# A change to a kernel

A Trainium2 kernel in raw Bass. Each change is traced through the code before it is run; then its result is given, and at the end why.

## The inputs

From the reference program:

~~~python
D_MODEL = 1024
BATCH = 1
SEQ = 256
DEPTH = 2
DEC_BATCH = 8
DEC_SEQ = 1
PAST_LEN = 2048
PAGE_SIZE = 128
N_EVEN = (DEPTH + 1) // 2
N_ODD = DEPTH // 2
ALPHA = (2 * DEPTH) ** 0.25
BETA = (8 * DEPTH) ** -0.25
LN_EPS = 1e-5
MIX_WIDTH = D_MODEL
A_HEADS = 4
A_DK = 128
A_DV = 128
A_WIDTH = A_HEADS * A_DV
A_CHUNK = 64
B_WIDTH = MIX_WIDTH - A_WIDTH
POOL_SIZES = (2, 4, 8, 16)
B_GROUPS = len(POOL_SIZES)
B_GW = B_WIDTH // B_GROUPS
POOL_CTX = max(POOL_SIZES) - 1
IN_A_WIDTH = 2 * A_HEADS * A_DK + 2 * A_WIDTH + B_WIDTH
C_HEADS = 16
C_KV_HEADS = 2
C_GROUP = C_HEADS // C_KV_HEADS
C_HD = 64
WINDOW = 128
C_SCALE = C_HD ** -0.5
IN_C_WIDTH = (C_HEADS + 2 * C_KV_HEADS) * C_HD
N_MEM = 256
M_HEADS = 4
M_HD = D_MODEL // M_HEADS
M_SCALE = M_HD ** -0.5
PEER_HEADS = 8
N_KEYS = 128
N_EXPERTS = N_KEYS * N_KEYS
PEER_DQ = 256
PEER_TOPK = 16
PEER_BLOCK = 128
kernel_name = 'hybrid_hgrn2_pool_swa_peer_step'
F32 = jnp.float32
~~~

The reference program's inputs, by name, type and shape:

~~~text
x_prompt: float32 [1, 256, 1024]
x_sample: float32 [8, 1, 1024]
mem_prompt: float32 [1, 256, 1024]
state_hgrn: float32 [1, 8, 4, 128, 128]
state_pool: float32 [1, 8, 15, 512]
cache_swa_k: float32 [1, 8, 128, 2, 64]
cache_swa_v: float32 [1, 8, 128, 2, 64]
cache_mem_k: float32 [2, 8, 256, 4, 256]
cache_mem_v: float32 [2, 8, 256, 4, 256]
w_in_a: float32 [1, 1024, 2560]
hgrn_gamma: float32 [2, 512]
hgrn_norm_g: float32 [1, 512]
pool_w: float32 [1, 4, 128, 128]
pool_scale: float32 [1, 512]
w_out_a: float32 [1, 1024, 1024]
w_in_c: float32 [1, 1024, 1280]
attn_sinks: float32 [1, 16]
w_out_c: float32 [1, 1024, 1024]
mem_wq: float32 [2, 1024, 1024]
mem_wkv: float32 [2, 1024, 2048]
mem_wo: float32 [2, 1024, 1024]
peer_wq: float32 [2, 1024, 2048]
peer_subkeys: float32 [2, 8, 2, 128, 128]
peer_u: float32 [2, 16384, 1024]
peer_v: float32 [2, 16384, 1024]
ln_g: float32 [2, 3, 1024]
ln_b: float32 [2, 3, 1024]
~~~

## The kernel

This version passes the check below. Parts that the changes do not touch are left out, as marked.

~~~python
from contextlib import ExitStack
import concourse.bass as bass
from concourse import mybir
F32 = mybir.dt.float32
F32R = mybir.dt.float32r
F16 = mybir.dt.float16
U32 = mybir.dt.uint32
ALU = mybir.AluOpType
ACT = mybir.ActivationFunctionType
AX = mybir.AxisListType.X
P = 128
D = 1024
DC = D // P
TP = 256
TS = 8
T = TP + TS
TX = T + 2
# ... lines 18 to 22 left out
CHUNK = 64
LEVELS = tuple(1 << i for i in range(6))
# ... lines 25 to 28 left out
HD = 64
# ... lines 30 to 33 left out
TOPK = 16
NKEYS = 128
LOWEST = -3.0e38
SLOTS = 4
HC = DC // 2
# ... lines 39 to 46 left out
        step = Step(nc, io, top)
        for layer in range(LAYERS):
# ... lines 49 to 61 left out
class Step:
    def __init__(self, nc, io, top):
        self.nc, self.io = nc, io
        self.sb = lambda name, shape, dt=F32, ctx=top: ctx.enter_context(nc.sbuf_tensor(name, shape, dt))
        self.ring, self.ring_lo = self.pair("slab_ring", [P, SLOTS, D], "slab_ring_lo", [P, SLOTS, DC, P])
# ... lines 67 to 83 left out
        self.v_split = nc.alloc_semaphore("v_half_slab_split")
# ... lines 85 to 95 left out
        for layer in range(LAYERS):
# ... lines 97 to 105 left out
    def pair(self, name, shape, name_r, shape_r, ctx=None):
        address = (self.nc.sbuf_base + 31) // 32 * 32
        one = self.sb(name, shape, ctx=ctx) if ctx else self.sb(name, shape)
        return one, self.nc.alloc_sbuf_tensor_at(name_r, shape_r, F32R, offset=address)
    def place_later_operand(self):
        if self.later is None:
            address = (self.nc.sbuf_base - 4 * 2 * DC * TX) // 32 * 32
# ... lines 113 to 121 left out
    def sem(self, name):
        s = self.nc.alloc_semaphore(name)
        self.layer_sems.append(s)
        return s
# ... lines 126 to 130 left out
        sem = {"vector": self.vector_done, "scalar": self.scalar_done, "gpsimd": self.gpsimd_done}[name]
# ... lines 132 to 138 left out
    def slot_free(self, sp, n):
# ... lines 140 to 144 left out
        else:
            sp.wait_ge(self.u_product if kind == "u" else self.v_split, 2 * (k + 1))
# ... lines 147 to 152 left out
    def wait_slab(self, engine, n):
        engine.wait_ge(self.slab_ready[n % SLOTS], 16 * (n // SLOTS + 1))
    def slab(self, n):
        return self.ring[:, n % SLOTS, :].rearrange("p (c m) -> p c m", c=DC)
# ... lines 157 to 181 left out
def split_high(step, act, n):
    nc, k = step.nc, step.split_number[n]
    step.wait_slab(act, n)
    for g in range(2):
# ... lines 186 to 191 left out
        nc.scalar.activation(step.slab_hi[:, (k + 1) % 2, cs], step.slab(n)[:, cs], ACT.Copy).then_inc(step.slab_hi_ready, 1)
def split_low(step, engine, n, halves):
    nc, k = step.nc, step.split_number[n]
    for g in halves:
        cs = slice(g * HC, (g + 1) * HC)
        engine.wait_ge(step.slab_hi_ready, 2 * k + g + 1)
        (nc.gpsimd if engine is nc.gpsimd else nc.vector).tensor_tensor(
            step.ring_lo[:, n % SLOTS, cs], step.slab(n)[:, cs], step.slab_hi[:, (k + 1) % 2, cs].bitcast(F32),
            ALU.subtract).then_inc(step.slab_lo_ready[g], 1)
def slabs_split(step, pool, n, halves=(0,)):
    for g in halves:
        pool.wait_ge(step.slab_lo_ready[g], step.split_number[n] + 1)
def product(step, pe, n, bank, s_part=None, operand=None, width=T, between=None):
    nc, k = step.nc, step.split_number[n]
    xh, xl = operand or step.operand
    wh, wl = step.slab_hi[:, (k + 1) % 2], step.ring_lo[:, n % SLOTS]
    out = step.ps[:, bank, 0:width]
    for c in range(DC):
        if c % HC == 0:
            pe.wait_ge(step.slab_lo_ready[c // HC], k + 1)
# ... lines 212 to 215 left out
        last = nc.tensor.matmul(out, wl[:, c, :], xh[:, c, :], start=False, stop=(c == DC - 1))
# ... lines 217 to 223 left out
class Fold:
    def __init__(self, step, layer, which, count, room, split=0):
        self.step, self.layer, self.which, self.count, self.split = step, layer, which, count, split
        self.base = step.used
# ... lines 228 to 250 left out
        self.read = step.sem(f"query_chunk_read_{tag}")
        self.corrected = step.sem(f"query_chunk_corrected_{tag}")
    bank = staticmethod(lambda k: (k + 3) % QUERY_BANKS)
# ... lines 254 to 258 left out
        step, nc = self.step, self.step.nc
# ... lines 260 to 281 left out
    def scalar(self, act, result, scale, after):
        step, nc = self.step, self.step.nc
        hi = step.operand[0]
        if not self.split:
            split_high(step, act, self.base)
        for c in range(DC):
            nc.scalar.activation(hi[:, c, :], step.mixed[:, c, :], ACT.Copy).then_inc(self.mixed_hi, 1)
# ... lines 289 to 334 left out
    def vector(self, dve, result, scale, after):
        step, nc = self.step, self.step.nc
        hi, lo = step.operand
        for c in range(DC):
            dve.wait_ge(self.mixed_hi, c + 1)
            nc.vector.tensor_tensor(lo[:, c, :], step.mixed[:, c, :], hi[:, c, :].bitcast(F32),
                                    ALU.subtract).then_inc(self.mixed_lo, 1)
# ... lines 342 to 348 left out
        scaled = lambda j: (dve.wait_ge(self.scaled_hi, j + 1),
                            nc.vector.scalar_tensor_tensor(out=step.later[:, 1, j, 0:T], in0=step.x[:, j, :], scalar=self.g(j),
                                                           in1=step.later[:, 0, j, 0:T].bitcast(F32), op0=ALU.mult,
                                                           op1=ALU.subtract).then_inc(self.scaled_lo, 1))
# ... lines 353 to 364 left out
        for j in range(DC):
            nc.vector.tensor_tensor(step.x[:, j, :], step.x[:, j, :], mean, ALU.subtract).then_inc(self.centred, 1)
# ... lines 367 to 396 left out
        step, nc = self.step, self.step.nc
# ... lines 398 to 437 left out
def out_and_peer_query(step, layer, big, qT, keys, keys_ready):
    nc, io = step.nc, step.io
    NQ = 2 * PH
    L = f"_{layer}"
    flat = big[:].rearrange("p n t -> p (n t)")
    fold = Fold(step, layer, 1, NQ, flat)
    step.rstd = flat[:, 16 * T:17 * T]
    xh, xl = step.operand
    result = lambda k: qT[:, k, :]
    with nc.Block(f"out_cross_{layer}", no_gpsimd_drain=True) as block:
# ... lines 448 to 451 left out
        def _(sp):
            for j in range(DC + NQ):
                step.load_until(sp, fold.base + j + 1 + SLOTS)
                if j == DC:
                    sp.dma_start(keys, io["subkeys"][layer]).then_inc(keys_ready, 16)
# ... lines 457 to 486 left out
        self.step, self.base, self.mem, self.bank_of = step, base, mem, bank
        self.values_T = None
        self.read = step.sem(f"memory_chunk_copied{layer}")
# ... lines 490 to 507 left out
        step, nc = self.step, self.step.nc
# ... lines 509 to 516 left out
        step, nc = self.step, self.step.nc
# ... lines 518 to 521 left out
def hgrn_pool_mixer(step, layer):
    nc, io, ps = step.nc, step.io, step.ps
    H4 = HEADS_A
    NP, NS = H4 * TP, H4 * TS
    base = step.used
    with ExitStack() as ctx:
        def sb(name, shape, c=ctx, dt=F32):
            return step.sb(name, shape, dt, ctx=c)
# ... lines 530 to 550 left out
        rows = sb("sample_value_key_rows", [NS, 2, P])
# ... lines 552 to 554 left out
        NB = 3
# ... lines 556 to 572 left out
        def difference(dve, i):
            if i >= NB:
                dve.wait_ge(s_pd, 2 + i - NB + 1)
            half = LEVELS[i]
            c = cum[:].rearrange("p (n t) -> p n t", t=2 * half)
            nc.vector.tensor_tensor(lev[:, i % NB, :].rearrange("p (n t) -> p n t", t=2 * half), c,
                                    c[:, :, half - 1:half].to_broadcast([P, NP // (2 * half), 2 * half]),
                                    ALU.subtract).then_inc(s_dif, 1)
# ... lines 581 to 596 left out
        memory = MemoryProducts(step, layer, base + 20, (mem_hi, mem_lo), 4)
        memory.values_T = values_T
        with ExitStack() as c1, nc.Block("mixer_in", no_gpsimd_drain=True) as block:
# ... lines 600 to 646 left out
            def _(pe):
                def first_product():
                    wh, wl = step.slab_hi[:, 1], step.ring_lo[:, base % SLOTS]
                    out = ps[:, 0, 0:T]
                    for c in range(DC):
                        if c % HC == 0:
                            pe.wait_ge(x_split, c // HC + 1)
                            pe.wait_ge(step.slab_hi_ready, c // HC + 1)
                        nc.tensor.matmul(out, wh[:, c, :], xh[:, c, :], start=(c == 0), stop=False)
                    for c in range(DC):
                        if c % HC == 0:
                            pe.wait_ge(x_low, c // HC + 1)
                        nc.tensor.matmul(out, wh[:, c, :], xl[:, c, :], start=False, stop=False)
                    for c in range(DC):
                        if c % HC == 0:
                            pe.wait_ge(step.slab_lo_ready[c // HC], 1)
# ... lines 663 to 721 left out
            def _(dve):
                link = lambda ins, wait=True: step.link(dve, "vector", ins, wait)
                for g, cs in enumerate(x_halves):
                    dve.wait_ge(x_split, g + 1)
                    nc.vector.tensor_tensor(xl[:, cs], step.x[:, cs], xh[:, cs].bitcast(F32), ALU.subtract).then_inc(x_low, 1)
# ... lines 727 to 730 left out
                nc.vector.tensor_tensor(lbt[:, 1:3, :], gam[:], lbt[:, 0:1, :].to_broadcast([P, 2, H4]),
                                        ALU.subtract).then_inc(s_low, 1)
# ... lines 733 to 738 left out
                def level_mask(i):
                    half = (LEVELS + (CHUNK,))[i]
# ... lines 741 to 745 left out
                def decays(n):
# ... lines 747 to 755 left out
                    elif n == H4 + 1:
# ... lines 757 to 759 left out
                        nc.vector.tensor_tensor(chunks(kd), ends, chunks(cum), ALU.subtract).then_inc(s_kd, 1)
# ... lines 761 to 791 left out
        base = step.used
        with ExitStack() as c1, nc.Block("mixer_attention", no_gpsimd_drain=True) as block:
# ... lines 794 to 972 left out
            def _(act):
# ... lines 974 to 982 left out
                nc.scalar.activation(rows[:].rearrange("p w f -> p (w f)"), ps[0:NS, 6, 0:2 * P], ACT.Copy).then_inc(s_row, 1)
# ... lines 984 to 1024 left out
            def _(pool):
# ... lines 1026 to 1045 left out
                src, skipped, first = u_ext, 0, 0
                for g in range(H4):
# ... lines 1048 to 1053 left out
                    nc.gpsimd.tensor_tensor(dst[:, g - without:, first:], src[:, g - skipped:, first:],
                                            src[:, g - skipped:, first - shift:W - shift], ALU.add).then_inc(s_win, 1)
# ... lines 1056 to 1059 left out
                nc.gpsimd.tensor_tensor(pooled[:, :, 0:TP], pooled[:, :, 0:TP], u_ext[:, :, CTX:],
                                        ALU.subtract).then_inc(s_pool, 1)
# ... lines 1062 to 1066 left out
            def _(dve):
                link = lambda ins, wait=True: step.link(dve, "vector", ins, wait)
                def masked(n, bank, mask):
# ... lines 1070 to 1076 left out
                    half = CHUNK if n == 1 else LEVELS[n - 2]
# ... lines 1078 to 1098 left out
                def sample_windows():
# ... lines 1100 to 1103 left out
                    nc.vector.tensor_tensor(pooled[:, :, TP:T], sums[:], s_ext[:, :, :, CTX],
                                            ALU.subtract).then_inc(s_pool, 1)
# ... lines 1106 to 1111 left out
                first = tiles(kd)[:, :, 0, :]
                nc.vector.tensor_tensor(first, first, end_of[:, :, 1].to_broadcast([P, 2 * H4, CHUNK]), ALU.mult).then_inc(s_sc, 1)
# ... lines 1114 to 1152 left out
def window_mixer(step, layer):
    nc, io, ps = step.nc, step.io, step.ps
    base = step.used
    with ExitStack() as ctx:
        def sb(name, shape, c=ctx, dt=F32):
            return step.sb(name, shape, dt, ctx=c)
# ... lines 1159 to 1176 left out
        with nc.Block("window_in", no_gpsimd_drain=True) as block:
# ... lines 1178 to 1205 left out
            def _(act):
                split_high(step, act, base + 1)
                for j in range(12):
                    split_high(step, act, base + j + 2)
                    if j >= 8:
                        cs = slice(2 * (j - 8), 2 * (j - 7))
# ... lines 1212 to 1222 left out
        base = step.used
        with ExitStack() as c1, nc.Block("window_prompt", no_gpsimd_drain=True) as block:
            NB = 3
            sc = sb("scores", [P, NB, 3 * P], c1)
            pt = sb("probabilities_T", [P, 2, 3 * P], c1)
            neg = sb("negative_maxima", [P, NB, 2], c1)
            den = sb("denominators", [P, NB, 2], c1)
            esk = sb("sink_terms", [P, NB, 2], c1)
# ... lines 1231 to 1242 left out
            memory.values_T = sb("memory_values_T1", [P, 2, NMEM], c1)
            QK = ((0, P), (P, 3 * P))
            @block.gpsimd
            def _(pool):
# ... lines 1247 to 1251 left out
                for e in range(2):
                    rows = slice(e * HD, (e + 1) * HD)
                    for kv in range(KV):
                        own = bass.AP(own_q, 40 * kv + 4 * e, [own_q[:].ap[0], [128, TS // 2], [80, 2], [1, 4]])
                        nc.gpsimd.tensor_copy(own[rows], step.q[rows, 4 * kv:4 * kv + 4, TP:T].rearrange(
# ... lines 1257 to 1271 left out
            def _(pe):
                def scores(h):
                    e, j, kv = h % 2, h // 2, h // (HEADS_C // KV)
                    rows = slice(e * HD, (e + 1) * HD)
                    if h >= 2:
                        pe.wait_ge(s_mk, h - 1)
                    nc.tensor.matmul(ps[:, h % 2, 0:P], step.q[rows, j, 0:P], kT[rows, kv, 0:P], start=True, stop=True)
                    nc.tensor.matmul(ps[:, h % 2, P:3 * P], step.q[rows, j, P:TP], kT[rows, kv, 0:TP], start=True,
# ... lines 1280 to 1318 left out
            def _(dve):
# ... lines 1320 to 1322 left out
                def head_scores(h):
# ... lines 1324 to 1329 left out
                    for t, (lo, hi) in enumerate(QK):
                        last = nc.vector.tensor_reduce(neg[:, b, t:t + 1], sc[:, b, lo:hi], AX, ALU.max, negate=True)
                    link(last)
                    nc.vector.tensor_scalar(neg[:, b, :], neg[:, b, :], nsnk[:, h:h + 1], None, ALU.min).then_inc(s_m, 1)
                def head_rest(h):
# ... lines 1335 to 1338 left out
                    for t, (lo, hi) in enumerate(QK):
                        last = nc.vector.tensor_scalar(sc[:, b, lo:hi], sc[:, b, lo:hi], den[:, b, t:t + 1], None, ALU.mult)
                    last.then_inc(s_p, 1)
                def head_out(h):
                    e = h % 2
                    rows = slice(e * HD, (e + 1) * HD)
                    dve.wait_ge(s_o, h + 1)
                    nc.vector.tensor_copy(step.mixed[rows, h // 2, 0:TP], ps[rows, 4 + h % 2, 0:TP]).then_inc(s_oc, 1)
# ... lines 1347 to 1357 left out
            def _(act):
                def head_exp(h):
# ... lines 1360 to 1363 left out
                    for t, (lo, hi) in enumerate(QK):
                        nc.scalar.activation(sc[:, b, lo:hi], sc[:, b, lo:hi], ACT.Exp, bias=neg[:, b, t:t + 1],
# ... lines 1366 to 1389 left out
        with ExitStack() as c1, nc.Block("window_sample", no_gpsimd_drain=True) as block:
            ss = sb("sample_scores", [P, P], c1)
            rows_o = sb("sample_output_rows", [P, P], c1)
            sm = sb("sample_small", [P, 3], c1)
# ... lines 1394 to 1444 left out
            def _(dve):
# ... lines 1446 to 1456 left out
                for e in range(2):
                    rows = slice(e * HD, (e + 1) * HD)
                    nc.vector.tensor_copy(dst[rows, :, :, TP:T], o[rows, :, e])
def cross_attention(step, layer):
    nc, io, ps = step.nc, step.io, step.ps
    base = step.used
    L = f"_{layer}"
    ck, cv = step.cache
    NR = P // MH
    with ExitStack() as ctx:
        own = step.own[:, 0:TS * MH * 2 * NR]
        own_row = bass.AP(step.own, 0, [step.own[:].ap[0], [MH * 2 * NR + 1, TS], [2 * NR, MH], [NR, 2]])
        with ExitStack() as c1, nc.Block("cross_attention" + L, no_gpsimd_drain=True) as block:
# ... lines 1470 to 1472 left out
            sm = step.sb("cross_small" + L, [P, 2, 2, 2], ctx=c1)
            ss = step.sb("cross_sample_p" + L, [P, NMEM], ctx=c1)
            ssm = step.sb("cross_sample_small" + L, [P, 2], ctx=c1)
# ... lines 1476 to 1668 left out
def peer(step, layer):
    nc, io, ps = step.nc, step.io, step.ps
    L = f"_{layer}"
    with ExitStack() as ctx:
# ... lines 1673 to 1686 stand in the diff
GATE_SCALE = 2.0 ** 14
GROUPS = TP // GROUP
FIRST_GROUPS = PLAIN + 4
LAST_GROUPS = NKEYS - 6
def groups_before(n):
# ... lines 1692 to 1698 stand in the diff
    ub = step.slabs[base][1]
    keys = scratch[:, 0:2 * PH * P].rearrange("p (k n) -> p k n", n=P)
    xh, xl = step.operand
    selT = step.squares[:, 0:3, 0:TP]
    gelu_part = step.squares[:, 3:5, 0:TP]
    at = 2 * PH * P
    def take(n, dt=F32):
        nonlocal at
        at += n
        v = scratch[:, at - n:at]
        return v if dt == F32 else v.bitcast(dt)
    padded = take(2 * PH * 32).rearrange("p (k n) -> p k n", n=32)
    NB = 3
    GBANKS = 5
    iota = ps[:, 7, 0:P]
    with ExitStack() as c1, nc.Block("peer_up" + L, no_gpsimd_drain=True) as block:
        hi = step.sb("u_hi" + L, [P, 4, HC, P], F32R, ctx=c1)
        pick = step.sb("selections" + L, [P, 3, 3, P], ctx=c1)
        pick_s = step.sb("decoded_selections" + L, [P, 3, TOPK], ctx=c1)
        row_f = step.sb("decoded_rows_float" + L, [P, 2, TOPK], ctx=c1)
        token_of = step.sb("decoded_token" + L, [P, TS], ctx=c1)[:]
        rows = step.sb("one_hot_gates" + L, [P, NB, PIECES, GROUP, P], F16, ctx=c1)
        gate16 = step.sb("gates_half" + L, [P, TP], F16, ctx=c1)
        gate_parts = step.squares[:, 5:7].rearrange("p c t -> p (c t)")[:, 0:PIECES * TP].rearrange("p (w t) -> p w t", w=PIECES)
        den = step.sb("gate_sums" + L, [P, 3, PH], ctx=c1)
# ... lines 1724 to 1726 left out
        s_hi = step.sem("u_hi_ready" + L)
# ... lines 1728 to 1736 left out
        s_r = step.sem("vector_one_hots_ready" + L)
        s_ab = step.sem("absolute_distances_ready" + L)
        s_c = step.sem("scalar_one_hots_ready" + L)
        s_gp = step.sem("gate_product_ready" + L)
# ... lines 1741 to 1746 stand in the diff
            with sp.Fori(1, NKEYS // SLOTS) as i:
                for s in range(SLOTS):
                    sp.wait_ge(step.u_product, half_done(SLOTS * i + s - SLOTS, 1))
                    sp.dma_start(step.ring[:, s, :], io["u"][layer * P + SLOTS * i + s]).then_inc(step.slab_ready[s], 16)
            step.loaded = base + NKEYS
            step.load_until(sp, base + NKEYS + SLOTS)
# ... lines 1753 to 1755 left out
        def _(pool):
            def split(i, s):
                for g in range(2):
                    pool.wait_ge(s_hi, 2 * (SLOTS * i + s) + g + 1)
                    buf = (2 * s + g) % 4
                    nc.gpsimd.tensor_tensor(step.ring_lo[:, s, g * HC:(g + 1) * HC, :],
                                            step.slab(s)[:, g * HC:(g + 1) * HC, :], hi[:, buf].bitcast(F32),
                                            ALU.subtract).then_inc(step.u_split, 1)
            with pool.Fori(0, NKEYS // SLOTS) as i:
                for s in range(SLOTS):
                    split(i, s)
            pool.wait_ge(step.u_split, 2 * (ub + NKEYS))
        @block.tensor
        def _(pe):
            def scores(t):
# ... lines 1771 to 1773 left out
                else:
                    pe.wait_ge(keys_ready, 16)
                for k in range(2 * PH):
                    last = nc.tensor.matmul(ps[0:b - a, 2 + k // 4, (k % 4) * P:(k % 4 + 1) * P], qT[:, k, a:b], keys[:, k, :],
# ... lines 1778 to 1789 left out
            def up(i, s, first):
                if not (first and s < 2):
                    pe.wait_ge(s_g, SLOTS * i + s - 1)
                bank = ps[:, s % 2, 0:T]
                for g in range(2):
                    pe.wait_ge(step.u_split, 2 * (ub + SLOTS * i + s) + g + 1)
                    buf = (2 * s + g) % 4
                    for k in range(HC):
                        c = g * HC + k
                        nc.tensor.matmul(bank, hi[:, buf, k, :], xh[:, c, :], start=(c == 0), stop=False)
                        nc.tensor.matmul(bank, hi[:, buf, k, :], xl[:, c, :], start=False, stop=False)
                        last = nc.tensor.matmul(bank, step.ring_lo[:, s, c, :], xh[:, c, :], start=False,
# ... lines 1802 to 1810 left out
            def gates(g):
# ... lines 1812 to 1814 left out
                if g >= GBANKS:
                    pe.wait_ge(s_ga, g - GBANKS + 1)
                for k in range(GROUP):
                    for w in range(PIECES):
                        last = nc.tensor.matmul(ps[:, 2 + g % GBANKS, k * P:(k + 1) * P], rows[:, g % NB, w, k, :],
# ... lines 1820 to 1825 left out
            for t, (first, end) in enumerate(((SLOTS, 8), (8, 28), (28, PLAIN))):
# ... lines 1827 to 1830 left out
                with pe.Fori(first // SLOTS, end // SLOTS) as i:
                    for s in range(SLOTS):
                        up(i, s, False)
            for n in range(PLAIN, NKEYS):
# ... lines 1835 to 1838 left out
                for g in groups_after(n):
                    gates(g)
        @block.scalar
        def _(act):
            def high(i, s, g, first=False):
                if g == 0:
                    act.wait_ge(step.slab_ready[s], ready(i))
                if not first:
                    act.wait_ge(step.u_product, half_done(SLOTS * i + s - 2, g))
                buf = (2 * s + g) % 4
                nc.scalar.activation(hi[:, buf], step.slab(s)[:, g * HC:(g + 1) * HC, :], ACT.Copy).then_inc(s_hi, 1)
            def gelu(i, s):
                act.wait_ge(step.u_product, half_done(SLOTS * i + s, 1))
                nc.scalar.activation(big[:, SLOTS * i + s, :], ps[:, s % 2, 0:T], ACT.Gelu_apprx_tanh).then_inc(s_g, 1)
            def gelu_in_parts(n):
# ... lines 1854 to 1862 left out
                nc.scalar.activation(big[:, n, gated:T], bank[:, gated:T], ACT.Gelu_apprx_tanh).then_inc(s_g, 1)
            def store_gates(n, g):
                act.wait_ge(s_gp, g + 1)
                nc.scalar.activation(big[:, n + 1:NKEYS, g * GROUP:(g + 1) * GROUP],
                                     ps[:, 2 + g % GBANKS, :].rearrange("p (k n) -> p n k", k=GROUP)[:, n + 1:NKEYS, :],
# ... lines 1868 to 1879 left out
            for s in range(2):
                for g in range(2):
                    high(0, s, g, first=True)
            with act.Fori(0, PLAIN // SLOTS) as i:
                for s in range(SLOTS):
                    ahead = (i, s + 2) if s < 2 else (i + 1, s - 2)
                    high(*ahead, 0)
                    gelu(i, s)
                    high(*ahead, 1)
# ... lines 1889 to 1892 left out
            for n in range(PLAIN, NKEYS):
                if n + 2 < NKEYS:
                    high((n + 2) // SLOTS, (n + 2) % SLOTS, 0)
                gelu_in_parts(n)
                if n + 2 < NKEYS:
                    high((n + 2) // SLOTS, (n + 2) % SLOTS, 1)
                if n == FIRST_GROUPS - 1:
                    act.wait_ge(s_sel, 2)
                    one_hot_columns(1)
                for g in groups_after(n):
# ... lines 1903 to 1908 stand in the diff
            rest = take(2 * PH * P).rearrange("p (k n) -> p k n", n=P)
            val = take(2 * PH * TOPK).rearrange("p (k n) -> p k n", n=TOPK)
            idx = take(2 * PH * TOPK, U32).rearrange("p (k n) -> p k n", n=TOPK)
            idxf = take(2 * PH * TOPK).rearrange("p (h q n) -> p h q n", h=PH, q=2)
# ... lines 1913 to 1918 left out
            def route(t, heads, score, chosen):
                NQ, H = 2 * heads, slice(0, heads)
# ... lines 1921 to 1937 left out
                shape = [P, heads, TOPK, TOPK]
                link(nc.vector.tensor_tensor(cand[:, H].rearrange("p h (a b) -> p h a b", a=TOPK),
                                             v4[:, :, 0, :].unsqueeze(3).to_broadcast(shape),
                                             v4[:, :, 1, :].unsqueeze(2).to_broadcast(shape), ALU.add))
# ... lines 1942 to 1956 left out
                nc.vector.tensor_tensor(chosen(2).rearrange("p (h n) -> p h n", h=heads), best[:, H],
                                        best[:, H, 0:1].to_broadcast([P, heads, TOPK]), ALU.subtract)
                link(last)
                for half, (op, by) in enumerate(((ALU.logical_shift_right, 4), (ALU.bitwise_and, TOPK - 1))):
# ... lines 1961 to 1967 left out
                    link(nc.vector.tensor_tensor(e4, e4, idxf[:, H, half, :].unsqueeze(2).to_broadcast(shape), ALU.mult))
                    link(nc.vector.reduce_sum(chosen(half), eq, axis=AX))
                nc.vector.tensor_copy(partf[:, 0, 0:1], part[:, 0, 0:1]).then_inc(s_rt, 1)
            link(nc.vector.memset(padded, 0.0))
            for h in range(PH):
                last = nc.vector.tensor_copy(padded[:, 2 * h:2 * h + 2, (h % 4) * TS:(h % 4 + 1) * TS],
                                             qT[:, 2 * h:2 * h + 2, TP:T])
# ... lines 1975 to 1989 left out
            link(nc.vector.scalar_tensor_tensor(out=row_f[:, 0, :], in0=pick_s[:, 1, :], scalar=float(NKEYS), in1=pick_s[:, 0, :],
                                                op0=ALU.mult, op1=ALU.add))
            link(nc.vector.scalar_tensor_tensor(out=row_f[:, 1, :], in0=pick_s[:, 0, :], scalar=float(NKEYS), in1=pick_s[:, 1, :],
                                                op0=ALU.mult, op1=ALU.add))
            link(nc.vector.tensor_scalar(row_f[:, 1, :], row_f[:, 1, :], float(TS), token, ALU.mult, ALU.add))
            if layer:
                link(nc.vector.tensor_scalar(row_f[:, 0, :], row_f[:, 0, :], float(layer * NKEYS * NKEYS), None, ALU.add))
            dve.wait_ge(s_w, 3)
            for r in range(2):
                lanes, some = slice(64 * r, 64 * r + 64), slice(8 * r, 8 * r + 8)
                nc.vector.tensor_copy(row_index[lanes], row_f[lanes, :, some])
                nc.vector.tensor_copy(row_gate[lanes, :], pick_s[lanes, 2, some])
# ... lines 2002 to 2008 left out
            link(nc.vector.scalar_tensor_tensor(out=gate_parts[:, 1], in0=selT[:, 2], scalar=GATE_SCALE, in1=gate_parts[:, 0],
                                                op0=ALU.mult, op1=ALU.subtract))
            def one_hots(g):
                if g >= NB:
                    dve.wait_ge(s_gp, g - NB + 1)
                shape = [P, GROUP, P]
                if g % 2 == 0:
                    nc.vector.tensor_tensor(cols[:, g % NB], iota.unsqueeze(1).to_broadcast(shape),
                                            selT[:, 1, g * GROUP:(g + 1) * GROUP].unsqueeze(2).to_broadcast(shape),
                                            ALU.is_equal)
                for k in range(GROUP):
                    token = slice(g * GROUP + k, g * GROUP + k + 1)
                    for w in range(PIECES):
                        last = nc.vector.tensor_scalar(rows[:, g % NB, w, k, :], iota, selT[:, 0, token],
                                                       gate_parts[:, w, token], ALU.is_equal, ALU.mult)
                last.then_inc(s_r, 1)
            def apply_gates(n, g):
                dve.wait_ge(s_gc, g + 1)
                h = big[:, 0:n + 1, g * GROUP:(g + 1) * GROUP]
                nc.vector.scalar_tensor_tensor(out=h, in0=ps[:, 2 + g % GBANKS, :].rearrange("p (k n) -> p n k", k=GROUP)[:, 0:n + 1, :],
                                               scalar=1.0 / GATE_SCALE, in1=h, op0=ALU.mult, op1=ALU.mult).then_inc(s_ga, 1)
            for g in range(NB):
                one_hots(g)
            for n in range(PLAIN, NKEYS):
                gated = GROUP * groups_before(n)
                if gated:
                    dve.wait_ge(s_g, n + 1)
                    nc.vector.tensor_tensor(big[:, n, 0:gated], gelu_part[:, (n - FIRST_GATED) % 2, 0:gated],
                                            big[:, n, 0:gated], ALU.mult).then_inc(s_wm, 1)
                for g in groups_after(n):
# ... lines 2039 to 2048 stand in the diff
    vb = step.slabs[base][1]
    HALF = D // 2
    NG = TOPK // 2
    NB = 4
    room = step.squares[:].rearrange("p c t -> p (c t)")
    dense = room[:, 0:NKEYS * TS]
# ... lines 2055 to 2059 left out
                       room[:, 2062 + 20 * t:2063 + 20 * t])
    flat = big[:].rearrange("p n t -> p (n t)")
    z = [flat[:, 0:D], flat[:, D:2 * D], flat[0:TS, 2 * D:3 * D]]
    FREED = -(-3 * D // T)
    TOKENS_AT = (13, 16, 19, 21, 23, 25)
# ... lines 2065 to 2073 stand in the diff
        s_y = step.sem("down_half_product_ready" + L)
        s_dense = step.sem("decoded_hidden_copied" + L)
        s_out = step.sem("decoded_hidden_stored" + L)
        s_hid = step.sem("decoded_hidden_gathered" + L)
        s_got = [step.sem(f"gathered_rows{b}_ready{L}") for b in range(NB)]
# ... lines 2079 to 2087 left out
        s_std = step.sem("decoded_deviation_ready" + L)
        s_var = step.sem("decoded_variance_ready" + L)
        def token_round(r):
            t, g = r // 2, r % 2
            a, b = TOKEN_TILES[t]
# ... lines 2093 to 2098 stand in the diff
                for s in range(SLOTS):
                    sp.wait_ge(step.v_split, 2 * (vb + SLOTS * i + s + 1 - SLOTS))
                    sp.dma_start(step.ring[:, s, :], io["v"][layer * P + SLOTS * i + s]).then_inc(step.slab_ready[s], 16)
            step.loaded = base + NKEYS
            step.load_until(sp, base + NKEYS + SLOTS)
        @block.gpsimd
        def _(pool):
            nc.gpsimd.memset(own, 0.0).then_inc(s_zero, 1)
            pool.wait_ge(s_zero, 1)
            hidden_of = step.hidden.rearrange("p (n o) -> (p n) o", o=1)
            v_rows = io["v"].rearrange("n p d -> (n p) d")
# ... lines 2110 to 2117 stand in the diff
                                             bass.IndirectOffsetOnAxis(row_index[:, 1, j:j + 1], 0)).then_inc(s_hid, 16)
            pool.wait_ge(s_val, 1)
            for j in range(NB, NG):
                fetch(j)
        @block.scalar
        def _(act):
            def high(i, s, first):
                n = SLOTS * i + s
                act.wait_ge(step.slab_ready[s], 16 * (base // SLOTS + 1) + 16 * i)
                for g in range(2):
                    if not (first and s < 2):
                        act.wait_ge(s_y, 2 * n + g - 3)
                    if g:
# ... lines 2131 to 2139 stand in the diff
                        nc.scalar.activation(got[:, 0, g * HALF:(g + 1) * HALF], ps[:, 6 + g, :], ACT.Copy).then_inc(s_part, 1)
                for r in range(6):
# ... lines 2142 to 2148 stand in the diff
                    stats, mv, std = small(2)
                    nc.scalar.activation(std[0:TS], mv[0:TS, 1:2], ACT.Sqrt, bias=step.eps[0:TS]).then_inc(s_std, 1)
            with act.Fori(UNROLLED // SLOTS, NKEYS // SLOTS) as i:
                for s in range(SLOTS):
                    high(i, s, False)
        @block.vector
        def _(dve):
            def low(i, s):
# ... lines 2157 to 2170 stand in the diff
                    nc.vector.reduce_sum(group_of, step.ident.rearrange("p (b t) -> p t b", t=32)[:, 0:TS, :],
                                         axis=AX).then_inc(s_tab, 1)
                if n == OWN_AT:
                    dve.wait_ge(s_hid, 16 * NG)
                    dve.wait_ge(s_tab, 1)
                    nc.vector.tensor_tensor(hidden, hidden, row_gate[:], ALU.mult).then_inc(s_gate, 1)
# ... lines 2177 to 2180 left out
                if n == SUM_FROM + 5:
# ... lines 2182 to 2185 left out
                    for g in range(2):
                        half = z[2][:, g * HALF:(g + 1) * HALF]
                        link(nc.vector.scalar_tensor_tensor(out=half, in0=half, scalar=ALPHA, in1=ps[0:TS, (4, 6)[g], :],
                                                            op0=ALU.mult, op1=ALU.add))
                        last = nc.vector.bn_stats(stats[:, 6 * g:6 * g + 6], half)
                    link(last)
                    nc.vector.bn_aggr(mv, stats).then_inc(s_var, 1)
                if n == UNROLLED - 1:
                    dve.wait_ge(s_std, 1)
                    link(nc.vector.reciprocal(std, std))
                    link(nc.vector.tensor_scalar(z[2], z[2], mv[:, 0:1], std, ALU.subtract, ALU.mult))
            with dve.Fori(UNROLLED // SLOTS, NKEYS // SLOTS) as i:
                for s in range(SLOTS):
                    low(i, s)
        @block.tensor
        def _(pe):
# ... lines 2202 to 2216 stand in the diff
                for g in range(2):
                    for q in range(NB):
                        if g == 0:
                            pe.wait_ge(s_got[q], 16 * (m + 1))
                        last = nc.tensor.matmul(ps[32 * q:32 * q + 32, 6 + g, :], own[:, NB * m + q, :],
                                                got[:, q, g * HALF:(g + 1) * HALF], start=(m == 0), stop=(m == NG // NB - 1))
                last.then_inc(s_val, 1)
            def add_groups():
                pe.wait_ge(s_part, 2)
                for g in range(2):
                    last = nc.tensor.matmul(ps[0:TS, (4, 6)[g], :], group_of, got[:, 0, g * HALF:(g + 1) * HALF],
                                            start=True, stop=True)
                last.then_inc(s_ys, 1)
            def token_transposes(r):
# ... lines 2231 to 2233 left out
                for k in range(HC):
                    last = nc.tensor.transpose(ps[0:b - a, 5, k * P:(k + 1) * P], step.x[:, g * HC + k, a:b], step.ident)
                last.then_inc(s_xt, 1)
            for n in range(UNROLLED):
# ... lines 2238 to 2244 left out
            with pe.Fori(UNROLLED // SLOTS, NKEYS // SLOTS - 1) as i:
                for s in range(SLOTS):
                    down(i, s, False, False)
            for s in range(SLOTS):
                down(NKEYS // SLOTS - 1, s, False, s == SLOTS - 1)
    step.used += NKEYS
    token_norm(step, layer, z, small, step.used if layer + 1 < LAYERS else None)
TOKEN_TILES = ((0, P), (P, TP), (TP, T))
def token_norm(step, layer, z, small, next_slab):
    nc, io, ps = step.nc, step.io, step.ps
    L = f"_{layer}"
    sub = layer * 3 + 2
    HALF = D // 2
    halves = [slice(g * HALF, (g + 1) * HALF) for g in range(2)]
    xh, xl = step.operand
    bank = lambda j: ps[:, (4 + j) % 8, 0:T]
# ... lines 2261 to 2264 left out
    with nc.Block("peer_norm" + L, no_gpsimd_drain=True) as block:
# ... lines 2266 to 2283 left out
        def _(dve):
# ... lines 2285 to 2295 left out
            def normed(t):
# ... lines 2297 to 2299 left out
                for g in range(2):
                    nc.vector.tensor_scalar(z[t][:, halves[g]], z[t][:, halves[g]], mv[:, 0:1], std, ALU.subtract,
# ... lines 2302 to 2310 left out
            def low(c):
                dve.wait_ge(s_ha, c + 1)
                nc.vector.tensor_tensor(xl[:, 2 * c + 1, :], step.x[:, 2 * c + 1, :], xh[:, 2 * c + 1, :].bitcast(F32), ALU.subtract)
# ... lines 2314 to 2325 left out
        def _(pe):
            for j in range(HC):
                nc.tensor.transpose(bank(j)[:, TP:T], z[2][:, j * P:(j + 1) * P], step.ident[0:TS, 0:TS])
            pe.wait_ge(s_z, 4)
            for j in range(HC, DC):
                nc.tensor.transpose(bank(j)[:, TP:T], z[2][:, j * P:(j + 1) * P], step.ident[0:TS, 0:TS])
            for t in range(2):
                for j in range(DC):
                    if j % HC == 0:
                        pe.wait_ge(s_zn, 2 * t + j // HC + 1)
# ... lines 2336 to 2355 left out
        def _(pool):
# ... lines 2357 to 2359 left out
            for c in range(DC // 2):
                pool.wait_ge(s_hv, c + 1)
                nc.gpsimd.tensor_tensor(xl[:, 2 * c, :], step.x[:, 2 * c, :], xh[:, 2 * c, :].bitcast(F32),
                                        ALU.subtract).then_inc(s_xl, 1)
            pool.wait_ge(s_xl, DC // 2)
_PROJ_COUNTS = (20 + 16 + 8 + 8 + 8 + 16, 12 + 16 + 8 + 8 + 8 + 16)
_OUTS = {
# ... lines 2367 to 2371 left out
    "mem_k_out": (LAYERS, P, DC, NMEM), "mem_v_out": (LAYERS, P, NMEM // P, D),
}
def _constants():
# ... lines 2375 to 2379 left out
    c[:, C_MEAN:C_MEAN + P] = 1 / D
# ... lines 2381 to 2395 left out
def kernel(**inputs):
# ... lines 2397 to 2400 left out
    def chunks(m):
        return m.reshape(m.shape[0], -1, P).transpose(2, 1, 0)
    def slabs(w):
        return w.reshape(DC, P, -1, P).transpose(2, 1, 0, 3).reshape(-1, P, D)
# ... lines 2405 to 2420 left out
    first = (part, [wc[:, :nq]] + dup)
    outs = (a["w_out_a"][0], a["w_out_c"][0])
    cols = []
    for layer in range(LAYERS):
        cols += [*first[layer], a["mem_wkv"][layer], outs[layer], a["mem_wq"][layer], a["mem_wo"][layer],
                 a["peer_wq"][layer]]
    arrays["proj"] = slabs(np.concatenate(cols, 1))
    arrays["u"] = a["peer_u"].reshape(LAYERS, P, P, DC, P).transpose(0, 2, 4, 3, 1).reshape(-1, P, D)
    arrays["v"] = a["peer_v"].reshape(LAYERS, P, P, D).transpose(0, 2, 1, 3).reshape(-1, P, D)
# ... lines 2430 to 2432 left out
    arrays["cache_v"] = a["cache_mem_v"].reshape(LAYERS, TS, 2, P, D).transpose(0, 1, 3, 2, 4)
# ... lines 2434 to 2442 left out
    io = {k: nc.dram_tensor(f"in_{k}", v.shape, F32, kind="ExternalInput").ap() for k, v in arrays.items()}
    for k, shape in _OUTS.items():
        io[k] = nc.dram_tensor(f"out_{k}", shape, F32, kind="ExternalOutput").ap()
# ... lines 2446 to 2449 left out
    y = o["y"].transpose(2, 1, 0).reshape(T, D)
# ... lines 2451 to 2463 left out
~~~

## The check

Each version is built for the chip and then run in the instruction-level simulator with its race detector on. The run must end, and the outputs must be finite and agree with the reference within bounds. A version can fail by a data race, a semaphore race, a deadlock, NaN or inf, wrong values, a read of memory that it has not written, or a refusal by the build. The simulator fills memory that was never written with NaN and refuses most reads of bytes that still belong to an earlier tile.

## Change 1, to the kernel above

~~~diff
--- before.py
+++ after.py
@@ -1673,14 +1673,16 @@
         big = step.sb("expert_activations" + L, [P, NKEYS, T], ctx=ctx)
         rows = step.sb("decoded_expert_rows" + L, [P, 2, TOPK // 2], U32, ctx=ctx)
         gates = step.sb("decoded_gates" + L, [P, TOPK // 2], ctx=ctx)
+        ahead = tuple(step.sb(name + L, shape, F32R, ctx=ctx) for name, shape in
+                      (("first_w_hi", [P, TP]), ("first_w_lo", [P, TP])))
         flat = big[:].rearrange("p n t -> p (n t)")
         end = NKEYS * T
         qT = flat[:, end - 2 * PH * T:].rearrange("p (k t) -> p k t", t=T)
         scratch = flat[:, end - 2 * PH * T - 8192:end - 2 * PH * T]
         keys_ready = step.sem("subkeys_ready" + L)
         out_and_peer_query(step, layer, big, qT, scratch[:, 0:2 * PH * P], keys_ready)
-        peer_up(step, layer, big, qT, scratch, keys_ready, rows, gates)
-        peer_down(step, layer, big, rows, gates)
+        peer_up(step, layer, big, qT, scratch, keys_ready, rows, gates, ahead)
+        peer_down(step, layer, big, rows, gates, ahead)
 PLAIN = 48
 GROUP = 4
 PIECES = 2
@@ -1692,7 +1694,7 @@
     return min(GROUPS, max(0, (n - FIRST_GROUPS) * GROUPS // (LAST_GROUPS - FIRST_GROUPS)))
 def groups_after(n):
     return range(groups_before(n), groups_before(n + 1))
-def peer_up(step, layer, big, qT, scratch, keys_ready, row_index, row_gate):
+def peer_up(step, layer, big, qT, scratch, keys_ready, row_index, row_gate, ahead):
     nc, io, ps = step.nc, step.io, step.ps
     L = f"_{layer}"
     base = step.used
@@ -1741,6 +1743,12 @@
         s_gc = step.sem("gates_stored" + L)
         s_ga = step.sem("gates_applied" + L)
         s_wm = step.sem("activations_gated" + L)
+        s_vh = step.sem("first_v_hi_ready" + L)
+        s_wh = step.sem("first_w_hi_ready" + L)
+        wh, wl = ahead
+        v_slot = (base + NKEYS) % SLOTS
+        assert 2 * ((NKEYS - 2) % SLOTS) % 4 == 0
+        chunks_of = lambda g: slice(g * HC, (g + 1) * HC)
         half_done = lambda n, g: 2 * (ub + n) + g + 1
         @block.sync
         def _(sp):
@@ -1903,6 +1911,12 @@
                     store_gates(n, g)
                     if g % 2 == 0 and g + NB < GROUPS:
                         one_hot_columns(g + NB)
+                if n == NKEYS - 2:
+                    act.wait_ge(s_ga, GROUPS)
+                    nc.scalar.activation(wh[:], big[:, 0, 0:TP], ACT.Copy).then_inc(s_wh, 1)
+                    step.wait_slab(act, base + NKEYS)
+                    for g in range(2):
+                        nc.scalar.activation(hi[:, g], step.slab(v_slot)[:, chunks_of(g), :], ACT.Copy).then_inc(s_vh, 1)
         @block.vector
         def _(dve):
             link = lambda ins, wait=True: step.link(dve, "vector", ins, wait)
@@ -2039,10 +2053,17 @@
                     apply_gates(n, g)
                     if g + NB < GROUPS:
                         one_hots(g + NB)
+                if n == NKEYS - 2:
+                    dve.wait_ge(s_wh, 1)
+                    nc.vector.tensor_tensor(wl[:], big[:, 0, 0:TP], wh[:].bitcast(F32), ALU.subtract)
+                    for g in range(2):
+                        dve.wait_ge(s_vh, g + 1)
+                        nc.vector.tensor_tensor(step.ring_lo[:, v_slot, chunks_of(g), :], step.slab(v_slot)[:, chunks_of(g), :],
+                                                hi[:, g].bitcast(F32), ALU.subtract).then_inc(step.v_split, 1)
     step.used += NKEYS
 FIRST_GATED = next(n for n in range(NKEYS) if groups_before(n))
 OWN_AT, VALUES_AT, SUM_FROM, UNROLLED = 10, (12, 18), 22, 32
-def peer_down(step, layer, big, row_index, row_gate):
+def peer_down(step, layer, big, row_index, row_gate, ahead):
     nc, io, ps = step.nc, step.io, step.ps
     L = f"_{layer}"
     base = step.used
@@ -2065,9 +2086,12 @@
     with ExitStack() as c1, nc.Block("peer_down" + L, no_gpsimd_drain=True) as block:
         hi, lo = (part[:].rearrange("p c t -> p (c t)")[:, 0:4 * HALF].rearrange("p (b f) -> p b f", b=4)
                   for part in step.operand)
+        address = (nc.sbuf_base + 31) // 32 * 32
+        got = step.sb("gathered_rows" + L, [P, NB, D], ctx=c1)
+        first_hi = nc.alloc_sbuf_tensor_at("first_v_hi" + L, [P, D], F32R, offset=address)
+        first_lo = step.ring_lo[:, base % SLOTS].rearrange("p c m -> p (c m)")
         wh = step.sb("w_hi" + L, [P, 2, TP], F32R, ctx=c1)
         wl = step.sb("w_lo" + L, [P, 2, TP], F32R, ctx=c1)
-        got = step.sb("gathered_rows" + L, [P, NB, D], ctx=c1)
         s_hi = step.sem("v_hi_ready" + L)
         s_wh = step.sem("w_hi_ready" + L)
         s_wl = step.sem("w_lo_ready" + L)
@@ -2093,6 +2117,7 @@
             return t, g, a, b
         @block.sync
         def _(sp):
+            sp.wait_ge(s_y, 2)
             sp.wait_ge(s_dense, 1)
             sp.dma_start(step.hidden, dense).then_inc(s_out, 16)
             with sp.Fori(1, NKEYS // SLOTS) as i:
@@ -2110,8 +2135,10 @@
             def fetch(j):
                 nc.gpsimd.indirect_dma_start(got[:, j % NB, :], None, v_rows,
                                              bass.IndirectOffsetOnAxis(row_index[:, 0, j:j + 1], 0)).then_inc(s_got[j % NB], 16)
-            for j in range(NB):
+            for j in range(1, NB):
                 fetch(j)
+            pool.wait_ge(s_y, 2)
+            fetch(0)
             pool.wait_ge(s_out, 16)
             for j in range(NG):
                 nc.gpsimd.indirect_dma_start(hidden[:, j:j + 1], None, hidden_of,
@@ -2131,9 +2158,11 @@
                         nc.scalar.activation(wh[:, s % 2, :], big[:, n, 0:TP], ACT.Copy).then_inc(s_wh, 1)
                     nc.scalar.activation(hi[:, (2 * s + g) % 4, :], step.ring[:, s, g * HALF:(g + 1) * HALF],
                                          ACT.Copy).then_inc(s_hi, 1)
-            nc.scalar.activation(dense.rearrange("p (n t) -> p n t", t=TS), big[:, :, TP:T], ACT.Copy).then_inc(s_dense, 1)
-            for n in range(UNROLLED):
+            for n in range(1, UNROLLED):
                 high(n // SLOTS, n % SLOTS, n < SLOTS)
+                if n == 1:
+                    nc.scalar.activation(dense.rearrange("p (n t) -> p n t", t=TS), big[:, :, TP:T],
+                                         ACT.Copy).then_inc(s_dense, 1)
                 if n == SUM_FROM:
                     act.wait_ge(s_val, NG // NB)
                     for g in range(2):
@@ -2142,7 +2171,7 @@
                     if n == TOKENS_AT[r] + 1:
                         t, g, a, b = token_round(r)
                         act.wait_ge(s_xt, r + 1)
-                        act.wait_ge(s_wl, FREED)
+                        act.wait_ge(s_wl, FREED - 1)
                         nc.scalar.activation(z[t][:, g * HALF:(g + 1) * HALF], ps[0:b - a, 5, :], ACT.Copy).then_inc(s_xc, 1)
                 if n == UNROLLED - 2:
                     act.wait_ge(s_var, 1)
@@ -2157,14 +2186,14 @@
                 n = SLOTS * i + s
                 for g in range(2):
                     if g:
-                        dve.wait_ge(s_wh, n + 1)
+                        dve.wait_ge(s_wh, n)
                         nc.vector.tensor_tensor(wl[:, s % 2, :], big[:, n, 0:TP], wh[:, s % 2, :].bitcast(F32),
                                                 ALU.subtract).then_inc(s_wl, 1)
-                    dve.wait_ge(s_hi, 2 * n + g + 1)
+                    dve.wait_ge(s_hi, 2 * n + g - 1)
                     buf = (2 * s + g) % 4
                     nc.vector.tensor_tensor(lo[:, buf, :], step.ring[:, s, g * HALF:(g + 1) * HALF],
                                             hi[:, buf, :].bitcast(F32), ALU.subtract).then_inc(step.v_split, 1)
-            for n in range(UNROLLED):
+            for n in range(1, UNROLLED):
                 low(n // SLOTS, n % SLOTS)
                 if n == 1:
                     nc.vector.reduce_sum(token_of, step.ident.rearrange("p (b t) -> p t b", t=TS), axis=AX)
@@ -2202,15 +2231,21 @@
             def down(i, s, first, final):
                 n = SLOTS * i + s
                 b = s % 2
-                pe.wait_ge(s_wl, n + 1)
+                if not first:
+                    pe.wait_ge(s_wl, n)
                 for g in range(2):
                     pe.wait_ge(step.v_split, 2 * (vb + n) + g + 1)
                     buf = (2 * s + g) % 4
+                    if first:
+                        half = slice(g * HALF, (g + 1) * HALF)
+                        v_hi, v_lo, w_hi, w_lo = first_hi[:, half], first_lo[:, half], ahead[0][:], ahead[1][:]
+                    else:
+                        v_hi, v_lo, w_hi, w_lo = hi[:, buf, :], lo[:, buf, :], wh[:, b, :], wl[:, b, :]
                     for t in range(2):
                         bank, ts = ps[:, 2 * t + g, :], slice(t * P, (t + 1) * P)
-                        nc.tensor.matmul(bank, wh[:, b, ts], hi[:, buf, :], start=first, stop=False)
-                        nc.tensor.matmul(bank, wl[:, b, ts], hi[:, buf, :], start=False, stop=False)
-                        last = nc.tensor.matmul(bank, wh[:, b, ts], lo[:, buf, :], start=False, stop=final)
+                        nc.tensor.matmul(bank, w_hi[:, ts], v_hi, start=first, stop=False)
+                        nc.tensor.matmul(bank, w_lo[:, ts], v_hi, start=False, stop=False)
+                        last = nc.tensor.matmul(bank, w_hi[:, ts], v_lo, start=False, stop=final)
                     last.then_inc(s_y, 1)
             def values(m):
                 pe.wait_ge(s_own, 1)
~~~

### Trace

1. The hunks, in order.
- `peer`: allocates `first_w_hi` and `first_w_lo`, [P, 256] F32R each, and passes `ahead` on.
- `peer_up` signature and set-up: semaphores `s_vh`, `s_wh`; `wh, wl = ahead`; `v_slot`; an assert; `chunks_of`.
- `peer_up` scalar at n = 126: waits `s_ga`, writes `wh`, waits for V slab 0, writes `hi[:, 0:2]`.
- `peer_up` vector at n = 126: writes `wl` and `ring_lo[:, v_slot]`, increments `v_split` twice.
- `peer_down` allocation: `got` moves ahead of `wh`/`wl`; `first_hi` is put at `got`'s address; `first_lo` is a view of `ring_lo`.
- `peer_down` sync: an added wait `s_y >= 2`.
- `peer_down` gpsimd: `fetch(0)` comes after 1..3 and after `s_y >= 2`.
- `peer_down` scalar: starts at n = 1, `dense` copy after n = 1, `FREED - 1`.
- `peer_down` vector: starts at n = 1, thresholds lowered.
- `peer_down` tensor: `down` picks other operands when `first`.

2. Names and space. Does `ahead` in the scalar body, `ahead = (i, s + 2) ...`, break the parameter? That assignment is local to `_(act)`, and `wh, wl = ahead` runs outside it. `act` uses only `wh`. The new tensors cost 2 * 256 * 4 = 2048 bytes per partition. `got` only moves. Total space cannot be formed because allocation lines are left out. `place_later_operand` computes an address from `sbuf_base`; where it is called is left out, so no conclusion rests on it.

3. Is `hi[:, 0:2]` free at n = 126? Buffers are `(2 * s + g) % 4`. Slab 126 has s = 2, buffers 0 and 1; slab 127 has s = 3, buffers 2 and 3. Slab 127's high copies were issued by act at n = 125. `gelu_in_parts(126)` consumes the product of slab 126; its wait is in left-out lines, but the plain form is `act.wait_ge(step.u_product, half_done(SLOTS * i + s, 1))`, and the bank is complete only after that half. Pool's reads of buffers 0 and 1 precede `u_split`, which PE waits before that product. So act's overwrite follows both readers, provided the left-out wait is that one.

4. Is `big[:, 0, 0:TP]` final? GROUPS = 64, FIRST_GROUPS = 52, LAST_GROUPS = 122. `groups_before(122)` = 70 * 64 // 70 = 64, so the last `apply_gates` runs at n = 121. Each increments `s_ga` once, hence 64. Every apply includes row 0. Act's `act.wait_ge(s_ga, GROUPS)` covers them, and `dve.wait_ge(s_wh, 1)` brings that ordering back to DVE. The Trainium skill warns that DVE's drain does not by itself make a same-engine read-after-write safe; here the `s_ga` to `s_wh` chain is a semaphore path.

5. Can the new waits cycle? DVE at n = 126 has passed n = 121. Act increments `s_wh` and `s_vh` without waiting for DVE's new work. V slab 0 is loaded by `load_until(sp, base + NKEYS + SLOTS)` into the slot of U slab 124, after `u_product` for 124, which precedes 126. PE's 127 uses high parts issued at n = 125. No edge returns, so no cycle appears.

6. The slot and the slab. The loops use s as slot number, so base is a multiple of 4 and `v_slot` is 0. `wait_slab` asks for 16 * ((base + 128) // 4 + 1), the count after exactly this load. DVE's subtract is in place over `ring`, reading what act has already read: `s_vh` g + 1 orders each half. U slab 124's low part in slot 0 was consumed before the V load. No other PE read of slot 0 remains.

7. `first_hi`: who wrote those bytes? In `peer_up` the first allocation in `c1` is `hi`, [P, 4, 4, 128]. In `peer_down` `got` is the first printed allocation in its `c1`, from the same stack level, after `peer_up`'s `c1` is closed. Lines 2055 to 2059 are left out, but the visible context carves them from `room`, a view of `squares`. So `first_hi`, 4096 bytes, covers `u_hi` buffers 0 and 1. Flat column g * 512 + k * 128 + m equals V column of half g. The type is F32R on writer and reader. The placing form matches `pair`, which allocates at the rounded base and lays an F32R name over it.

8. Does anything overwrite `first_hi` early? `got[:, 0]` spans bytes 0 to 4095 from that address, exactly `first_hi`. `got[:, 1]` begins at 4096. `fetch(0)` waits `s_y >= 2`, which PE raises at the last matmul of each half of `down(0)`. The later `wh` and `wl` lie after 16384 bytes. Fetches 1 to 3 touch U buffers 2 and 3 and other old tensors, whose users ended with the previous block; Pool itself waited `u_split` at its end.

9. `first_lo` is slot `base % SLOTS`, where base now includes NKEYS: 0 again. SP's first trip waits `v_split >= 2 * (vb + 1)`, already met by the early split, so this wait alone would let the DMA overwrite `first_lo`. The added `sp.wait_ge(s_y, 2)` stands earlier on the same queue and closes that. SP's later slots 1..3 hold data whose low part goes to `lo`, so `v_split` is enough for them.

10. Counts in `peer_down`. After half g of slab n, `s_hi` is 2(n - 1) + g + 1 = 2n + g - 1: n = 1 gives 1, 2; n = 31 gives 61, 62; n = 127 gives 253, 254. `s_wh` and `s_wl` are n. All three waits match. `v_split` still totals two per slab, two of them from `peer_up`, so 2(vb + n) + g + 1 holds for n = 0 and n = 127, and for vb = 128 in layer 1. All increments come from DVE.

11. Buffer reuse. Act at n = 2 waits `s_y >= 1 + g`, at n = 3 `>= 3 + g`, since `2 * n + g - 3` is kept and PE still increments for n = 0. `wh` slot n % 2 at g = 1 waits 2n - 2, both halves of n - 2. `lo` follows through `s_hi`.

12. `dense` and z. FREED = ceil(3072 / 264) = 12; z covers rows 0..11. `s_wl >= 11` means rows 1..11 have been read; row 0 was read in `peer_up`. The `dense` copy is on act after n = 1, before the earliest z write at n = 14. SP needs `s_y` 2, which depends only on work of `peer_up`, then `s_dense`; Pool's `s_out` wait follows. `s_got[0]` still gets 16 per fetch. No cycle.

13. First matmuls. `down` for n = 0 skips `s_wl`; `wh` and `wl` were written in the previous block, and DVE's later `v_split` increments follow its `wl`. Operands are [P, 128] stationary and [P, 512] moving, all F32R, output one bank, `start=first` unchanged. The values are the same products as before.

14. The riskiest access is PE's read of `first_hi` and `first_lo` against the gather and slab reload; `pool.wait_ge(s_y, 2)` and `sp.wait_ge(s_y, 2)` close both. Left are the unseen space total and the unseen placement of the later operand. The forecast is a pass.

Verdict before the run: it passes the check (chance of passing: 82 in 100).

### Result

The version read memory that it had not written, or went out of bounds.

~~~text
RuntimeError: Attempt to read data for sbuf tensor first_v_hi_0_10836 (id: 80) accessed memory that's potentially conflicting with
  - u_hi_0 (line 65, 
~~~

## Trying a fix

The message refuses a read of `first_v_hi_0` (10836 and id 80 are its own) because the bytes conflict with `u_hi_0`; line 65, the `self.sb` lambda, goes with `u_hi_0`, and the rest is cut. In `peer_up`, act at n = 126 writes V slab 0's high half through `hi[:, g]`. `peer_down` gives those bytes a second name, `first_hi`, which nothing writes, and `down(0)` reads it. An equal address hands over no ownership. `ring_lo` differs: DVE writes it and PE reads it under that name, as with `ahead`. A repair needs one handle for write and read. It is placed over `hi` buffers 0 and 1 in `peer_up`, written and read there, and kept on `step`. A separate allocation would also give one handle for write and read, but takes 4096 more bytes of an unseen total, which may not have room for them.

~~~diff
--- before.py
+++ after.py
@@ -1715,5 +1715,8 @@
     iota = ps[:, 7, 0:P]
     with ExitStack() as c1, nc.Block("peer_up" + L, no_gpsimd_drain=True) as block:
+        hi_at = (nc.sbuf_base + 31) // 32 * 32
         hi = step.sb("u_hi" + L, [P, 4, HC, P], F32R, ctx=c1)
+        step.first_hi = nc.alloc_sbuf_tensor_at("first_v_hi" + L, [P, D], F32R, offset=hi_at)
+        first_hi = step.first_hi[:].rearrange("p (c m) -> p c m", c=DC)
         pick = step.sb("selections" + L, [P, 3, 3, P], ctx=c1)
         pick_s = step.sb("decoded_selections" + L, [P, 3, TOPK], ctx=c1)
@@ -1917,5 +1920,6 @@
                     step.wait_slab(act, base + NKEYS)
                     for g in range(2):
-                        nc.scalar.activation(hi[:, g], step.slab(v_slot)[:, chunks_of(g), :], ACT.Copy).then_inc(s_vh, 1)
+                        nc.scalar.activation(first_hi[:, chunks_of(g), :], step.slab(v_slot)[:, chunks_of(g), :],
+                                             ACT.Copy).then_inc(s_vh, 1)
         @block.vector
         def _(dve):
@@ -2060,5 +2064,5 @@
                         dve.wait_ge(s_vh, g + 1)
                         nc.vector.tensor_tensor(step.ring_lo[:, v_slot, chunks_of(g), :], step.slab(v_slot)[:, chunks_of(g), :],
-                                                hi[:, g].bitcast(F32), ALU.subtract).then_inc(step.v_split, 1)
+                                                first_hi[:, chunks_of(g), :].bitcast(F32), ALU.subtract).then_inc(step.v_split, 1)
     step.used += NKEYS
 FIRST_GATED = next(n for n in range(NKEYS) if groups_before(n))
@@ -2087,7 +2091,6 @@
         hi, lo = (part[:].rearrange("p c t -> p (c t)")[:, 0:4 * HALF].rearrange("p (b f) -> p b f", b=4)
                   for part in step.operand)
-        address = (nc.sbuf_base + 31) // 32 * 32
         got = step.sb("gathered_rows" + L, [P, NB, D], ctx=c1)
-        first_hi = nc.alloc_sbuf_tensor_at("first_v_hi" + L, [P, D], F32R, offset=address)
+        first_hi = step.first_hi
         first_lo = step.ring_lo[:, base % SLOTS].rearrange("p c m -> p (c m)")
         wh = step.sb("w_hi" + L, [P, 2, TP], F32R, ctx=c1)
~~~

Act now writes all 1024 columns as `first_v_hi`, DVE reads them under that name and so does `down(0)`. Byte addresses, semaphores and the space total stay as they were. `got[:, 0]` still waits for `s_y` 2, and fetches 1 to 3 lie above byte 4096. The risks are whether ownership survives the close of `c1` and the placing of `got`, and a later fault in `peer_down` that the stopped run hid. Together they weigh moderately. Chance of passing: 80 in 100.

The patched version passed the check.

The run confirms that writing and reading under `first_v_hi` ends the refusal and that no second fault was hidden. Ownership survived the close of `c1` and the placing of `got`. The patch only quiets the check: engines, byte addresses, waits and counts are as before, and the early start on V slab 0 is kept whole. That the byte addresses are as before rests on the reading in step 7 of where `got` is placed, since lines 2055 to 2059 are left out; the message, which names `u_hi_0`, agrees with it. The separate allocation named in the cause was not run, nor was the patched version run on a chip.

## Why change 1 failed

The deciding rule is the check's own: the simulator refuses most reads of bytes that still belong to an earlier tile, here the one in `down(0)`, whatever the address and however well the semaphores order the read. Before the change, `peer_down` wrote and read the high parts of every V slab through one view, `hi` over `step.operand`, inside one block, so no bytes had to pass from one name to another.

On a chip the same bytes would likely be read correctly: `v_split` is raised after `s_vh`, and `fetch(0)` waits `s_y`. That is not run; by the code only the checker objects.

The trace in hindsight. Step 7 went wrong. It asked who wrote those bytes, and answered by address: "So `first_hi`, 4096 bytes, covers `u_hi` buffers 0 and 1." The address was right, and the patched version still relies on it. What the step left out was the name under which the bytes had been written, although the section on the check states the ownership rule.

The step also leaned on `pair`, as "The placing form matches". That precedent does not carry. In `pair` both names are made together, and `ring_lo`, for one, is written under its own name by `split_low` before `product` reads it. It shows that overlaid names build, not that one may be read unwritten.

Step 13's "were written in the previous block" holds for `ahead[0]` and `ahead[1]`, which are written and read through the same handles. The counts in steps 4, 6 and 10 hold on recount.

To carry over. When a change places a new tensor at an old address and reads through it data that is already there, check that the bytes are written under the name that reads them; equal addresses and correct semaphores do not satisfy a simulator that tracks which tile owns the bytes.
